# A change to a kernel

A Trainium2 kernel in raw Bass. Each change is traced through the code before it is run; then its result is given, and at the end why.

## The inputs

From the reference program:

~~~python
D_MODEL = 1024
BATCH = 1
SEQ = 256
DEPTH = 1
HEAD_DIM = 64
N_Q_HEADS = D_MODEL // HEAD_DIM
N_KV_HEADS = N_Q_HEADS // 4
Q_PER_KV = N_Q_HEADS // N_KV_HEADS
ATTN_WIDTH = N_Q_HEADS * HEAD_DIM
KV_WIDTH = N_KV_HEADS * HEAD_DIM
WINDOW = 128
ATTN_BLOCK = 128
ROPE_THETA = 10000.0
CONV_WIDTH = D_MODEL
CONV_KERNEL = 3
N_BRANCH = 2
IN_WIDTH = ATTN_WIDTH + 2 * KV_WIDTH + 3 * CONV_WIDTH + N_BRANCH * D_MODEL
N_EXPERTS = 32
TOP_K = 4
D_FF = D_MODEL
SWIGLU_LIMIT = 7.0
SWIGLU_ALPHA = 1.702
MOE_BLOCK = 128
RMS_EPS = 1e-5
kernel_name = "hybrid_swa_shortconv_moe_block"
_drawn_inputs = setup_inputs
def setup_inputs(seed: int = 0) -> dict:
    key = jax.random.key(seed)
    ks = jax.random.split(key, 20)
    f32 = jnp.float32
    nrm = lambda k, shape, s: jax.random.normal(k, shape, f32) * s
    L = DEPTH
    return {
        "x": nrm(ks[0], (BATCH, SEQ, D_MODEL), 1.0),
        "g_mix": 1.0 + nrm(ks[1], (L, D_MODEL), 0.02),
        "w_in": nrm(ks[2], (L, D_MODEL, IN_WIDTH), D_MODEL ** -0.5),
        "b_in": nrm(ks[3], (L, IN_WIDTH), 0.02),
        "sinks": nrm(ks[4], (L, N_Q_HEADS), 0.5),
        "w_conv": nrm(ks[5], (L, CONV_KERNEL, CONV_WIDTH), CONV_KERNEL ** -0.5),
        "w_attn_o": nrm(ks[6], (L, ATTN_WIDTH, D_MODEL), ATTN_WIDTH ** -0.5),
        "w_conv_o": nrm(ks[7], (L, CONV_WIDTH, D_MODEL), CONV_WIDTH ** -0.5),
        "w_out": nrm(ks[8], (L, D_MODEL, D_MODEL), D_MODEL ** -0.5),
        "g_ffn": 1.0 + nrm(ks[9], (L, D_MODEL), 0.02),
        "w_router": nrm(ks[10], (L, D_MODEL, N_EXPERTS), D_MODEL ** -0.5),
        "b_router": nrm(ks[11], (L, N_EXPERTS), 0.01),
        "w_gate": nrm(ks[12], (L, N_EXPERTS, D_MODEL, D_FF), D_MODEL ** -0.5),
        "b_gate": nrm(ks[13], (L, N_EXPERTS, D_FF), 0.02),
        "w_up": nrm(ks[14], (L, N_EXPERTS, D_MODEL, D_FF), D_MODEL ** -0.5),
        "b_up": nrm(ks[15], (L, N_EXPERTS, D_FF), 0.02),
        "w_down": nrm(ks[16], (L, N_EXPERTS, D_FF, D_MODEL), D_FF ** -0.5),
        "b_down": nrm(ks[17], (L, N_EXPERTS, D_MODEL), 0.02),
        "g_final": 1.0 + nrm(ks[18], (D_MODEL,), 0.02),
    }
def setup_inputs(seed=0):
    import zlib
    import numpy as np
    out = dict(_drawn_inputs(seed))
    spreads = {}
    factors = {'sinks': 4.911, 'b_gate': 6.776, 'b_up': 8.0, 'b_down': 6.53, 'g_final': 2.902}
    for name, (base, spread) in spreads.items():
        noise = np.random.default_rng([zlib.crc32(name.encode()), seed]).standard_normal(out[name].shape)
        drawn = base * np.exp(spread * noise) if base else spread * noise
        out[name] = __import__('jax').numpy.asarray(drawn.astype(out[name].dtype))
    for name, factor in factors.items():
        out[name] = (out[name] * factor).astype(out[name].dtype)
    return out
~~~

## The kernel

This version passes the check below. Parts that the changes do not touch are left out, as marked.

~~~python
from contextlib import ExitStack
import concourse.bass as bass
import numpy as np
from concourse import mybir
F32 = mybir.dt.float32
F32R = mybir.dt.float32r
BF16 = mybir.dt.bfloat16
I32 = mybir.dt.int32
U32 = mybir.dt.uint32
ALU = mybir.AluOpType
ACT = mybir.ActivationFunctionType
AX = mybir.AxisListType
P = 128
D = 1024
KB = D // P
T = 256
TT = T // P
HD = 64
NQ = D // HD
NKV = NQ // 4
NE = 32
# ... lines 22 to 24 left out
CW = 64
CAP = 64
NJ = T * TOPK // CAP - 1
NK = T // CAP - 1
NEVER = 999.0
MASKED = -3.0e38
PW = 256
NIN = 6 * NKV + 2
NP1 = NIN + 12
RING1 = 3
RUN = 4
RUNS = KB // RUN
RING = 32 // RUN
# ... lines 38 to 40 left out
UNROLL = 4
# ... lines 42 to 69 left out
class Steps:
    def __init__(self, eng, sem):
        self.eng, self.sem, self.n, self.base = eng, sem, 0, 0
    def link(self, ins):
        ins.then_inc(self.sem, 1)
        self.n += 1
        self.eng.wait_ge(self.sem, self.base + self.n)
    def begin_loop(self, i, per_turn):
        self.at, self.per_turn, self.before = self.n, per_turn, self.base
# ... lines 79 to 83 left out
def hybrid_block(nc, A, out):
    ctx = ExitStack()
    with ctx:
        def sb(name, shape, dt=F32):
            return ctx.enter_context(nc.sbuf_tensor(name, shape, dt))
        def sem(name):
            return ctx.enter_context(nc.semaphore(name))
# ... lines 91 to 93 left out
        xres = sb("xres", [P, TT, D])
        normed_at = -(-nc.sbuf_base // 32) * 32
        normed = sb("normed", [P, TT, D])
# ... lines 97 to 111 stand in the diff
        G = sb("G", [P, TT, CW], BF16)
        tri16 = sb("tri16", [P, 2 * P], BF16)
        pos = sb("pos", [P, TT, NE + 1])
        wgt = sb("wgt", [P, TT, NE + 1])
        Mf = sb("Mf", [P, TT, NE])
# ... lines 117 to 119 left out
        psum = ctx.enter_context(nc.psum_tensor("psum", [P, 8, 512], F32))
# ... lines 121 to 129 left out
        wH, wL = (parts("wH", at_slot(12), [P, 2, 2, KB, P]),
                  parts("wL", at_slot(14), [P, 2, 2, KB, P]))
        mH, mL = parts("mH", mt_at, [P, KB, T]), parts("mL", normed_at, [P, KB, T])
# ... lines 133 to 138 stand in the diff
        vcur = ph1[:, 1024:1152].rearrange("p (a c) -> p a c", a=TT)
        q = ph1[:, 1152:1664].rearrange("p (b t) -> p b t", b=2)
        sm = work[:, 0:1536]
        pT = work[:, 1536:3072].rearrange("p (n q) -> p n q", q=P)
        raw = work[:, 3072:3584].rearrange("p (b t) -> p b t", b=2)
        swp = work[:, 3584:4096].rearrange("p (b t) -> p b t", b=2)
# ... lines 145 to 150 stand in the diff
        gm = work[:, 1024:1536]
        sg = work[:, 1536:2048]
        uc = work[:, 2048:2560]
# ... lines 154 to 160 stand in the diff
        lg = work[:, 4352:4416].rearrange("p (t e) -> p t e", t=TT)
        top8 = work[:, 4416:4432].rearrange("p (t k) -> p t k", t=TT)
        topf = work[:, 4432:4448].rearrange("p (t k) -> p t k", t=TT)
        topw = work[:, 4448:4456].rearrange("p (t k) -> p t k", t=TT)
        tops = work[:, 4456:4458]
        topi = sb("topi", [P, TT, 8], U32)
# ... lines 167 to 172 stand in the diff
        ovE, ovK, ovR = (work[0:NE, 4380 + n * NJ:4380 + (n + 1) * NJ] for n in range(3))
        posO = work[:, 4608:4608 + TT * NJ].rearrange("p (t j) -> p t j", t=TT)
        wgtO = work[:, 4608 + 2 * NJ:4608 + 4 * NJ].rearrange("p (t j) -> p t j", t=TT)
        eid = sb("eid", [1, NJ], I32)
# ... lines 177 to 183 stand in the diff
        x_in, par_in, cst_in, small_in = sem("x_in"), sem("par_in"), sem("cst_in"), sem("small_in")
        picked, pick_ready = sem("picked"), sem("pick_ready")
        bias_in, bias_cut, bias_rest = sem("bias_in"), sem("bias_cut"), sem("bias_rest")
        dve_step, act_step, pool_step = sem("dve_step"), sem("act_step"), sem("pool_step")
        ssq_ready, ms_ready, rstd_ready, normed_ready = (sem("ssq_ready"), sem("ms_ready"), sem("rstd_ready"),
                                                         sem("normed_ready"))
        par_turned, par_ready, x_turned, hT_ready = sem("par_turned"), sem("par_ready"), sem("x_turned"), sem("hT_ready")
        blocks_done = sem("blocks_done")
# ... lines 192 to 198 left out
        cc_ready, u_ready, vcur_ready = sem("cc_ready"), sem("u_ready"), sem("vcur_ready")
        z_ready, gates_ready = sem("z_ready"), sem("gates_ready")
        scores_ready, max_ready, p_ready, exp_ready = (sem("scores_ready"), sem("max_ready"), sem("p_ready"),
# ... lines 202 to 209 stand in the diff
                                                     sem("wT_ready"))
        G_ready, Gw_ready, gathered, xe_ready = sem("G_ready"), sem("Gw_ready"), sem("gathered"), sem("xe_ready")
        gmin_ready, sig_ready, act_ready = sem("gmin_ready"), sem("sig_ready"), sem("act_ready")
        act_turned, aT_ready, S_turned, S_ready, ysb_ready, scattered = (
            sem("act_turned"), sem("aT_ready"), sem("S_turned"), sem("S_ready"), sem("ysb_ready"), sem("scattered"))
        ov_pe, ov_dve = sem("ov_pe"), sem("ov_dve")
        bdn_in = sem("bdn_in")
# ... lines 217 to 295 left out
        def _(pe):
            def bank(b, lo=0, n=512):
                return psum[:, b, lo:lo + n]
            def project_T(b, n, par, src):
                high, low = src
                for m in range(2):
                    pe.wait_ge((wL0_ready, wL1_ready)[m], n + 1)
                    for k in range(KB):
                        for w, x in ((wH, low), (wH, high), (wL, high)):
                            mm = pe.matmul(bank(b, m * T, T), w[:, par, m, k, :], x[:, k, :],
                                           start=(k == 0 and x is low), stop=(k == KB - 1 and w is wL))
                    mm.then_inc(blocks_done, 1)
            def project(b, n, par, src):
# ... lines 309 to 311 left out
                for t in range(TT):
                    for k in range(KB):
                        for x, w in ((low, wH), (high, wH), (high, wL)):
                            mm = pe.matmul(bank(b, t * PW, PW).rearrange("p (m n) -> p m n", m=2),
                                           x[:, k, t * P:(t + 1) * P], w[:, par, :, k, :],
                                           start=(k == 0 and x is low), stop=(k == KB - 1 and w is wL))
                mm.then_inc(blocks_done, 2)
            def turn_normed(done):
                for k in range(KB):
                    for t in range(TT):
                        tr = pe.transpose(bank(3 + k // 2, (k % 2) * T + t * P, P), normed[:, t, k * P:(k + 1) * P], ident)
# ... lines 323 to 330 stand in the diff
            pe.wait_ge(hT_ready, KB)
            project_T(7, 0, 0, (hH, hL))
            project(6, 1, 1, (hH, hL))
            with pe.Fori(0, NKV) as i:
# ... lines 335 to 341 left out
                for m in range(2):
                    mm = pe.matmul(psum[:, 4 + m, :].rearrange("p (h s) -> p h s", h=2), q[:, m, P:2 * P],
# ... lines 344 to 365 left out
                for kb in range(2):
                    for h in range(2):
                        mm = pe.matmul(o[64 * h:64 * h + 64, :, 1, :], vcur[:, kb, :],
# ... lines 369 to 374 left out
            for i in range(NKV):
                for src in ((zH, zL), (aH, aL)):
                    if n >= NIN + 3:
                        pe.wait_ge(branch_read, n - NIN - 2)
                    if i == 0 and src[0] is zH:
                        pe.wait_ge(zL_ready, NKV)
                    elif i == 0:
# ... lines 382 to 402 stand in the diff
            pe.matmul(bank(7, 96, NE), one16, Mb[:, 0, :], start=True, stop=False)
            pe.matmul(bank(7, 96, NE), tr16, Mb[:, 1, :], start=False, stop=True)
            pe.matmul(bank(7, 128, NE), one16, Mb[:, 0, :], start=True, stop=False)
            pe.matmul(bank(7, 128, NE), one16, Mb[:, 1, :], start=False, stop=True).then_inc(ranks_ready, 1)
            def gather(nth):
                pe.wait_ge(G_ready, nth + 1)
                for k in range(KB):
                    for t in range(TT):
                        for part in range(3):
# ... lines 412 to 417 stand in the diff
                        pe.matmul(psum[64 * h:64 * h + 64, b, :], chosen[:, :], bias3[:, bias_of, h * 512:(h + 1) * 512],
                                  start=True, stop=False, tile_position=(0, 64 * h))
                for r in range(first_r, first_r + RUNS):
                    s = phys((c * EP + r) % RING)
                    pe.wait_ge(slot_full[s], uses(c * EP + r))
                    w = ring[:, s, :].rearrange("p (k n) -> p k n", k=RUN)
                    for k2 in range(RUN):
                        k = RUN * (r % RUNS) + k2
                        for h in range(2):
                            mm = pe.matmul(psum[64 * h:64 * h + 64, b, :], src[:, k, :], w[:, k2, h * 512:(h + 1) * 512],
                                           start=(bias_of is None and k == 0), stop=(k == KB - 1),
# ... lines 429 to 436 stand in the diff
                                       ysb[64 * h:64 * h + 64, :], start=False, stop=False, skip_group_check=True,
                                       tile_position=(64 * h, 0))
                mm.then_inc(scattered, 1)
            def turn_weights(j):
                pe.wait_ge(Gw_ready, j + 1)
                for t in range(TT):
                    tr = pe.transpose(bank(4, t * P, P), Gw[:, t, :, :].rearrange("p h c -> p (h c)"), ident)
                tr.then_inc(S_turned, 1)
            def turn_act(j):
                pe.wait_ge(act_ready, j + 1)
# ... lines 447 to 483 stand in the diff
            with pe.If(nov > 0):
                for t in range(TT):
                    pe.transpose(psum[0:NE, 6, t * P:(t + 1) * P], pos[:, t, 0:NE], ident)
                for t in range(TT):
                    mm = pe.matmul(psum[0:NE, 6, 256:257], Mf[:, t, :], cst[:, C_ONE:C_ONE + 1], start=(t == 0),
                                   stop=(t == TT - 1))
                mm.then_inc(ov_pe, 1)
# ... lines 491 to 496 left out
                for t in range(TT):
                    pe.matmul(bank(6, 352 + (2 + t) * NJ, NJ), posT[:, t * P:(t + 1) * P], ovE, start=True, stop=False)
                    mm = pe.matmul(bank(6, 352 + (2 + t) * NJ, NJ), ones[0:NE, :], ovK, start=False, stop=True)
                mm.then_inc(ov_pe, 1)
                with pe.Fori(0, nov) as j:
# ... lines 502 to 507 stand in the diff
                    wide(5, xe, 0, RUNS, uses, 1)
                    turn_act(j + NE)
                    turn_weights(j + NE)
                    pe.wait_ge(aT_ready, j + (NE + 1))
# ... lines 512 to 514 left out
        def _(act_e):
            act_e.dma_start(cst[:, :], A["constants"]).then_inc(cst_in, 16)
# ... lines 517 to 526 stand in the diff
                    nc.scalar.activation(normed[:, t, :], xres[:, t, :], ACT.Square,
                                         accum_out=small[:, col + t:col + t + 1]).then_inc(ssq_ready, 1)
            def split_high(n, s, uses, par, fresh=False):
                act_e.wait_ge(piece_full[s], uses)
                for m in range(2):
                    if not fresh:
                        act_e.wait_ge(blocks_done, n * 2 + (m - 3))
                    nc.scalar.copy(wH[:, par, m, :, :],
                                   slot(s).rearrange("p (k n) -> p k n", k=KB)[:, :, m * P:(m + 1) * P],
                                   ).then_inc(wH_ready, 1)
# ... lines 537 to 559 left out
            with act_e.Fori(0, NKV) as i:
# ... lines 561 to 577 left out
                for t in range(TT):
                    for h in range(4):
                        n, at = t * 4 + h, (h * P, 512 + h * T)[t]
                        s = sm[:, at:at + (t + 1) * P]
                        ins = nc.scalar.activation(s, s, ACT.Exp, bias=small[:, 16 + n:17 + n],
                                                   accum_out=small[:, 24 + n:25 + n])
# ... lines 584 to 587 left out
                for which, b, col, due in ((ga, 0, GA, 7), (gc, 1, GC, 8)):
# ... lines 589 to 594 left out
                    if which is ga:
                        split_high_in_turn(i, 6)
                        act_e.wait_ge(pT_turned, i + 1)
                        nc.scalar.copy(pT[:, 0:4, :].rearrange("p n q -> p (n q)"), psum[:, 3, :]).then_inc(pT_ready, 1)
                        nc.scalar.copy(pT[:, 4:12, :].rearrange("p n q -> p (n q)"),
                                       psum[:, 4:6, :].rearrange("p b n -> p (b n)")).then_inc(pT_ready, 1)
                act_e.wait_ge(o_ready, i + 1)
# ... lines 602 to 608 stand in the diff
                if n == NIN + 6:
                    act_e.wait_ge(bias_rest, 1)
                    nc.scalar.copy(bias3[0:2 * NE, :, :], bias[0:2 * NE]).then_inc(bias_cut, 1)
                if n + 1 < NP1:
                    split_high(n + 1, (n + 1) % RING1, 16 * ((n + 1) // RING1 + 1), (n + 1) % 2)
                i, second = (n - NIN) // 2, (n - NIN) % 2
# ... lines 615 to 637 stand in the diff
                               psum[:, 5, :].rearrange("p (b h c) -> p b h c", b=4, h=2)).then_inc(aT_ready, 1)
            def take_y(used):
                act_e.wait_ge(weights_used, used)
                nc.scalar.copy(ysb, psum[:, 7, :]).then_inc(ysb_ready, 1)
# ... lines 642 to 663 stand in the diff
            act_e.wait_ge(x2_ready, 1)
            square_sums(48)
        @block.vector
        def _(dve):
            v = nc.vector
            steps = Steps(dve, dve_step)
            def ms(col):
                v.tensor_scalar(small[:, col + 2:col + 4], small[:, col:col + 2], 1.0 / D, EPS, ALU.mult,
                                ALU.add).then_inc(ms_ready, 1)
# ... lines 673 to 696 left out
            dve.wait_ge(ssq_ready, 2)
            ms(0)
            dve.wait_ge(rstd_ready, 1)
# ... lines 700 to 706 stand in the diff
                v.scalar_tensor_tensor(hL[:, k, :], psum[:, 3 + k // 2, (k % 2) * T:(k % 2 + 1) * T], g1T[:, k:k + 1],
                                       hH[:, k, :].bitcast(F32), ALU.mult, ALU.subtract).then_inc(hT_ready, 1)
# ... lines 709 to 714 left out
            dve.wait_ge(blocks_done, 4)
            dve.wait_ge(small_in, 16 * 5)
            v.tensor_tensor(V, psum[:, 6, :].rearrange("p (t c) -> p t c", t=TT), bv.unsqueeze(1).broadcast_to([P, TT, PW]),
                            ALU.add).then_inc(bank6_read, 1)
            with dve.Fori(0, NKV) as i:
# ... lines 720 to 742 left out
                for b in range(2):
                    ins = v.scalar_tensor_tensor(u[:, b, 2:T + 2], psum[:, 1, b * T:(b + 1) * T],
# ... lines 745 to 748 left out
                for tap in range(3):
                    for b in range(2):
# ... lines 751 to 753 left out
                        else:
                            ins = v.scalar_tensor_tensor(ycv[:, b, :], u[:, b, tap:tap + T], w, ycv[:, b, :], ALU.mult, ALU.add)
# ... lines 756 to 762 left out
                for b in range(2):
                    ins = v.scalar_tensor_tensor(ycv[:, b, :],
# ... lines 765 to 778 left out
            flat = lambda x: x.rearrange("p m t -> p (m t)")
            for i in range(NKV):
                if i:
                    dve.wait_ge(merged_ready, i)
                for gate, tmp in ((gc, raw), (ga, swp)):
                    split_low(n + 1, None)
                    dve.wait_ge(blocks_done, 2 * (n + 1))
                    v.tensor_tensor(flat(tmp), psum[:, n % 3, :], flat(gate[:, 2 * i:2 * i + 2, :]), ALU.mult).then_inc(branch_read, 1)
                    n += 1
                dve.wait_ge(branch_read, 2 * (i + 1))
                v.tensor_tensor(raw, raw, swp, ALU.add).then_inc(msum_ready, 1)
                dve.wait_ge(mH_ready, i + 1)
                v.tensor_tensor(mL[:, 2 * i:2 * i + 2, :], raw, mH[:, 2 * i:2 * i + 2, :].bitcast(F32),
# ... lines 792 to 799 stand in the diff
                dve.wait_ge(blocks_done, 2 * (n + 1))
# ... lines 801 to 817 stand in the diff
            v.tensor_tensor(topw, top8[:, :, 0:TOPK], top8[:, :, 0:1].broadcast_to([P, TT, TOPK]),
                            ALU.subtract).then_inc(shifted_ready, 1)
# ... lines 820 to 823 left out
            for t in range(TT):
                ins = v.tensor_tensor(onehot[:, t], count_up[:, 0:NE].unsqueeze(1).broadcast_to([P, TOPK, NE]),
                                      topf[:, t, 0:TOPK].unsqueeze(2).broadcast_to([P, TOPK, NE]), ALU.is_equal)
            steps.link(ins)
            for t in range(TT):
# ... lines 829 to 834 stand in the diff
            steps.link(v.tensor_tensor(topw, topw, tops.unsqueeze(2).broadcast_to([P, TT, TOPK]), ALU.mult))
            for t in range(TT):
                ins = v.tensor_tensor(onehot[:, t], onehot[:, t], topw[:, t, :].unsqueeze(2).broadcast_to([P, TOPK, NE]),
                                      ALU.mult)
            steps.link(ins)
# ... lines 840 to 855 stand in the diff
                                          weights[:, t, at], ALU.is_equal, ALU.mult)
                ins.then_inc(Gw_ready, 1)
            def swiglu(j, used):
                dve.wait_ge(weights_used, used + RUNS)
                v.tensor_scalar(uc, psum[:, 4, :], LIMIT, -LIMIT, ALU.min, ALU.max)
                dve.wait_ge(weights_used, used + 2 * RUNS)
# ... lines 862 to 865 left out
                steps.link(v.tensor_copy(small[:, 60:61], small[:, 0:1]))
                v.tensor_tensor(act, uc, sg, ALU.mult).then_inc(act_ready, 1)
# ... lines 868 to 874 stand in the diff
            steps.link(ins)
            steps.link(v.tensor_reduce(small[:, 54:55], more[:, :], AX.X, ALU.add))
            v.tensor_copy(novt[:, :], small[:, 54:55]).then_inc(nov_ready, 1)
            with dve.Fori(0, NE // UNROLL) as it:
                steps.begin_loop(it, UNROLL)
                for c in range(UNROLL):
                    j = it * UNROLL + c
                    one_hot_weights(j, pos, wgt, bass.ds(j, 1))
# ... lines 883 to 888 stand in the diff
                dve.wait_ge(ov_pe, 1)
                v.tensor_copy(posT, psum[0:NE, 6, 0:T])
# ... lines 891 to 893 left out
                v.tensor_reduce(ovn, ovF, AX.X, ALU.add).then_inc(ov_dve, 1)
# ... lines 895 to 903 left out
                v.tensor_copy(small[:, 61:62], small[:, 0:1]).then_inc(ov_dve, 1)
# ... lines 905 to 909 left out
                at0 = steps.n
                with dve.Fori(0, nov) as j:
# ... lines 912 to 917 stand in the diff
            dve.wait_ge(scattered, nov + (NE + 1))
# ... lines 919 to 925 stand in the diff
            for t in range(TT):
                v.scalar_tensor_tensor(normed[:, t, :], xres[:, t, :], small[:, 52 + t:53 + t], gbc[:, :], ALU.mult,
                                       ALU.mult).then_inc(out_ready, 1)
        @block.gpsimd
        def _(pool):
            g = nc.gpsimd
            def rstd(nth, col):
                pool.wait_ge(ms_ready, nth)
# ... lines 934 to 944 left out
            with pool.Fori(0, NKV) as i:
                for c in range(1, 7):
# ... lines 947 to 949 left out
                        g.tensor_copy(vcur, V[:, :, bass.ds(i * HD, HD)]).then_inc(vcur_ready, 1)
                    if c == 5:
# ... lines 952 to 959 stand in the diff
                if n == NIN + 9:
# ... lines 961 to 973 stand in the diff
            pool.wait_ge(pick_ready, 1)
            with pool.Fori(0, NE) as j:
# ... lines 976 to 1000 left out
~~~

## The check

Each version is built for the chip and then run in the instruction-level simulator with its race detector on. The run must end, and the outputs must be finite and agree with the reference within bounds. A version can fail by a data race, a semaphore race, a deadlock, NaN or inf, wrong values, a read of memory that it has not written, or a refusal by the build. The simulator fills memory that was never written with NaN and refuses most reads of bytes that still belong to an earlier tile. The race detector takes semaphore waits and drains, with what follows from them, as order. Queue order serves between TensorE's matmuls and transposes, except in the row-tile case below; on another engine it does not order a compute instruction's write after an earlier compute instruction's read, whatever the distance. It also counts as data races, when nothing orders them, two engines on one PSUM bank and 32-partition quadrant, reads included; two matmuls from different row tiles of one tiling mode into one bank and quadrant; and two Pool instructions in which different Q7 cores both read or both write the same 16 partitions, the cores being counted from each operand's start partition. A wait on an engine's compute instruction covers its earlier compute instructions. Most reads of SBUF or PSUM bytes last written under another tensor's name are refused, padding included.

## Change 1, to the kernel above

~~~diff
--- before.py
+++ after.py
@@ -97,15 +97,16 @@
         ph1_at = -(-nc.sbuf_base // 32) * 32
         h2b = sb("h2b", [P, 3, TT, D], BF16)
         mt_at = -(-nc.sbuf_base // 32) * 32
-        mt = sb("mt", [P, KB, T])
+        sb("mt", [P, KB, T])
         gbc = sb("gbc", [P, D])
         wr = sb("wr", [P, KB, NE])
         bias3 = sb("bias3", [3 * NE, 2, D], BF16)
         pick = sb("pick", [3 * NE, NE], BF16)
         chosen = sb("chosen", [3 * NE, CW], BF16)
         work = sb("work", [P, 5120])
-        params = sb("params", [84, P])
-        parT = sb("parT", [P, 84])
+        xg = sb("xg", [P, 2, TT, KB, 32])
+        params = sb("params", [92, P])
+        parT = sb("parT", [P, 92])
         snk = sb("snk", [P, NQ])
         brt = sb("brt", [P, NE])
         small = sb("small", [P, 64])
@@ -133,6 +134,7 @@
         ga = slot(9).rearrange("p (k t) -> p k t", k=KB)
         gc = slot(10).rearrange("p (k t) -> p k t", k=KB)
         kz = slot(11).rearrange("p (g h t) -> p g h t", g=NKV, h=2)
+        h2k = h2b.rearrange("p a t (k i) -> p a (t k) i", k=KB)
         ph1 = nc.alloc_sbuf_tensor_at("ph1", [P, 3072], F32, offset=ph1_at)
         kT = ph1[:, 0:512].rearrange("p (b t) -> p b t", b=2)
         V = ph1[:, 512:1024].rearrange("p (a c) -> p a c", a=TT)
@@ -145,6 +147,8 @@
         ccs = ph1[:, 1664:2176].rearrange("p (b t) -> p b t", b=2)
         u = work[:, 4096:4096 + 2 * (T + 2)].rearrange("p (b t) -> p b t", b=2)
         ycv = ph1[:, 2176:2688].rearrange("p (b t) -> p b t", b=2)
+        xT = work[:, 0:2048].rearrange("p (k t) -> p k t", k=KB)
+        squares = [work[:, at:at + PW] for at in (2048, 2304, 3584, 3840, 4096, 4352, 4608, 4864)]
         Gw = work[:, 0:256].rearrange("p (t h c) -> p t h c", t=TT, h=2)
         S = work[:, 256:512]
         xe = work[:, 512:1024].rearrange("p (k c) -> p k c", k=KB)
@@ -154,7 +158,7 @@
         act = work[:, 2560:3072]
         act_runs = act.rearrange("p (h i r) -> p h i r", i=P, r=RUN)
         aT = work[:, 3072:3584].rearrange("p (k c) -> p k c", k=KB)
-        bdn = work[0:NE, 2560:3584]
+        bdn = normed[0:NE, 0, :]
         bias = work[0:3 * NE, 0:2048].rearrange("p (m n) -> p m n", m=2)
         ysb = work[:, 3584:4096]
         onehot = work[:, 4096:4352].rearrange("p (t k e) -> p t k e", t=TT, k=TOPK)
@@ -167,6 +171,8 @@
         more = work[:, 4608:4608 + NK * NE]
         bv = ph1[:, 2688:2688 + PW]
         wT = sb("wT", [NE, T])
+        Gr = work[:, 4712:4840].rearrange("p (t c) -> p t c", t=TT)
+        slot_r = work[:, 4840:4904]
         posT = work[0:NE, 4096:4096 + T]
         ovF = work[0:NE, 4360:4360 + NK]
         ovn, ovo = work[0:NE, 4372:4373], work[0:NE, 4373:4374]
@@ -177,7 +183,7 @@
         ident, tri, ones = cst[:, C_ID:C_ID + P], cst[:, C_TRI:C_TRI + P], cst[:, C_ONE:C_ONE + P]
         iota = cst[:, C_IOTA:C_IOTA + CW]
         count_up = cst[:, C_UP:C_UP + CW]
-        g1T, bT, wcT = parT[:, 0:8], parT[:, 8:60], parT[:, 60:84]
+        g1T, bT, wcT, g2T = parT[:, 0:8], parT[:, 8:60], parT[:, 60:84], parT[:, 84:92]
         piece_full = [sem(f"piece_full{s}") for s in range(RING1)]
         slot_full = [sem(f"slot_full{s}") for s in range(RING)]
         weights_used = sem("weights_used")
@@ -202,8 +208,10 @@
                                                        sem("exp_ready"))
         pT_turned, pT_ready, o_ready = sem("pT_turned"), sem("pT_ready"), sem("o_ready")
         branch_read, merged_ready, x1_ready = sem("branch_read"), sem("merged_ready"), sem("x1_ready")
-        h2T_turned, h2T_ready, logits_ready = sem("h2T_turned"), sem("h2T_ready"), sem("logits_ready")
-        part_ready, rest_ready = sem("part_ready"), sem("rest_ready")
+        x1_turned, xT_ready, logits_ready = sem("x1_turned"), sem("xT_ready"), sem("logits_ready")
+        xg_ready, high_ready, rest_ready, mid_ready, low_ready = (sem("xg_ready"), sem("high_ready"), sem("rest_ready"),
+                                                                  sem("mid_ready"), sem("low_ready"))
+        Gr_ready, slot_r_done, slot_r_ready = sem("Gr_ready"), sem("slot_r_done"), sem("slot_r_ready")
         shifted_ready, topexp_ready, M_ready, ranks_ready = (sem("shifted_ready"), sem("topexp_ready"),
                                                              sem("M_ready"), sem("ranks_ready"))
         nov_ready, wgt_ready, wT_turned, wT_ready = (sem("nov_ready"), sem("wgt_ready"), sem("wT_turned"),
@@ -323,8 +331,8 @@
                     if k % 2:
                         tr.then_inc(done, 1)
             pe.wait_ge(cst_in, 16)
-            pe.wait_ge(par_in, 48)
-            pe.transpose(bank(7, 0, 84), params[:, :], ident[0:84, 0:84]).then_inc(par_turned, 1)
+            pe.wait_ge(par_in, 64)
+            pe.transpose(bank(7, 0, 92), params[:, :], ident[0:92, 0:92]).then_inc(par_turned, 1)
             pe.wait_ge(normed_ready, 2)
             turn_normed(x_turned)
             pe.wait_ge(par_ready, 1)
@@ -382,21 +390,36 @@
                         pe.wait_ge(bank6_read, NKV + 1)
                     project_T(n % 3, n, n % 2, src)
                     n += 1
+            def turn_x1(i):
+                pe.wait_ge(x1_ready, i + 1)
+                if i == 3:
+                    pe.wait_ge(xT_ready, 1)
+                for k in range(2):
+                    for t in range(TT):
+                        at = i * PW + k * P
+                        tr = pe.transpose(bank(3 + i % 3, k * T + t * P, P), xres[:, t, at:at + P], ident)
+                tr.then_inc(x1_turned, 1)
+            def route(i):
+                pe.wait_ge(xT_ready, i + 1)
+                for k in range(2 * i, 2 * i + 2):
+                    for t in range(TT):
+                        mm = pe.matmul(bank(7 - t, 0, NE), xT[:, k, t * P:(t + 1) * P], wr[:, k, :],
+                                       start=(k == 0), stop=(k == KB - 1))
+                if i == NKV - 1:
+                    mm.then_inc(logits_ready, 1)
             pe.wait_ge(merged_ready, NKV)
             for i in range(NKV):
                 if i == 3:
                     pe.wait_ge(x1_ready, 1)
                 project(n % 3, n, n % 2, (mH, mL))
                 n += 1
-            pe.wait_ge(normed_ready, 4)
-            turn_normed(h2T_turned)
-            pe.wait_ge(small_in, 16 * 5)
-            pe.wait_ge(h2T_ready, 4)
-            for t in range(TT):
-                for k in range(KB):
-                    mm = pe.matmul(bank(7, t * NE, NE), mt[:, k, t * P:(t + 1) * P], wr[:, k, :],
-                                   start=(k == 0), stop=(k == KB - 1))
-            mm.then_inc(logits_ready, 1)
+                if i >= 2:
+                    route(i - 2)
+                if i >= 1:
+                    turn_x1(i - 1)
+            route(2)
+            turn_x1(3)
+            route(3)
             pe.wait_ge(M_ready, 1)
             one16, tr16 = tri16[:, P:2 * P], tri16[:, 0:P]
             pe.matmul(bank(7, 64, NE), tr16, Mb[:, 0, :], start=True, stop=True)
@@ -412,6 +435,11 @@
                             mm = pe.matmul(bank(6, k * CW, CW), h2b[:, part, t, k * P:(k + 1) * P], G[:, t, :],
                                            start=(t == 0 and part == 0), stop=(t == TT - 1 and part == 2))
                 mm.then_inc(gathered, 1)
+            def spread_r(nth):
+                pe.wait_ge(Gr_ready, nth + 1)
+                for t in range(TT):
+                    mm = pe.matmul(bank(4, 256, CW), ones, Gr[:, t, :], start=(t == 0), stop=(t == TT - 1))
+                mm.then_inc(slot_r_done, 1)
             def wide(b, src, c, first_r, uses, bias_of):
                 if bias_of is not None:
                     for h in range(2):
@@ -429,8 +457,8 @@
                                            tile_position=(0, 64 * h))
                     mm.then_inc(weights_used, 1)
             def scatter(nth, chunk):
-                pe.wait_ge(ysb_ready, chunk + 1)
-                pe.wait_ge(S_ready, chunk + 1)
+                pe.wait_ge(ysb_ready, chunk)
+                pe.wait_ge(S_ready, chunk)
                 for t in range(TT):
                     for h in range(2):
                         mm = pe.matmul(bank(2 * t + h), S[64 * h:64 * h + 64, t * P:(t + 1) * P],
@@ -447,37 +475,49 @@
                 for b in range(4):
                     tr = pe.transpose(bank(5, b * P, P), act_runs[:, b // RUN, :, b % RUN], ident)
                 tr.then_inc(act_turned, 1)
-            pe.wait_ge(part_ready, 3)
-            pe.wait_ge(h2T_ready, 4)
+            def spread_down_bias():
+                pe.wait_ge(wgt_ready, 1)
+                for t in range(TT):
+                    tr = pe.transpose(bank(6, t * P, P)[0:NE], wgt[:, t, 0:NE], ident)
+                tr.then_inc(wT_turned, 1)
+                pe.wait_ge(wT_ready, 1)
+                pe.wait_ge(bdn_in, 16)
+                pe.wait_ge(x1_ready, NKV)
+                for t in range(TT):
+                    for h in range(2):
+                        mm = pe.matmul(bank(2 * t + h), wT[:, t * P:(t + 1) * P], bdn[:, h * 512:(h + 1) * 512], start=True,
+                                       stop=False, skip_group_check=True)
+                mm.then_inc(scattered, 1)
+            def expert(j, c, uses):
+                pe.wait_ge(xe_ready, j + 1)
+                pe.wait_ge(picked, j + 1)
+                if j is not first_expert:
+                    pe.wait_ge(S_ready, j)
+                wide(4, xe, c, 0, uses, 0)
+                wide(5, xe, c, RUNS, uses, 1)
+                if j is first_expert:
+                    spread_down_bias()
+                else:
+                    scatter(j, j)
+                gather(j + 1)
+                turn_act(j)
+                turn_weights(j)
+                spread_r(j + 1)
+                pe.wait_ge(aT_ready, j + 1)
+                wide(7, aT, c, 2 * RUNS, uses, None)
+            pe.wait_ge(low_ready, NKV)
             gather(0)
-            pe.wait_ge(wgt_ready, 1)
-            for t in range(TT):
-                tr = pe.transpose(psum[0:NE, 5, t * P:(t + 1) * P], wgt[:, t, 0:NE], ident)
-            tr.then_inc(wT_turned, 1)
-            pe.wait_ge(wT_ready, 1)
-            pe.wait_ge(bdn_in, 16)
-            pe.wait_ge(x1_ready, NKV)
-            for t in range(TT):
-                for h in range(2):
-                    pe.matmul(bank(2 * t + h), wT[:, t * P:(t + 1) * P], bdn[:, h * 512:(h + 1) * 512], start=True,
-                              stop=False, skip_group_check=True)
             pe.wait_ge(bias_rest, 2)
-            with pe.Fori(0, NE // UNROLL) as it:
+            spread_r(0)
+            first_expert = 0
+            for c in range(UNROLL):
+                expert(c, c, lambda p: 16 * (p // RING + 1))
+            first_expert = None
+            with pe.Fori(1, NE // UNROLL) as it:
                 def uses(p):
                     return it * (16 * UNROLL * EP // RING) + 16 * (p // RING + 1)
                 for c in range(UNROLL):
-                    j = it * UNROLL + c
-                    pe.wait_ge(xe_ready, j + 1)
-                    pe.wait_ge(S_ready, j + 1)
-                    pe.wait_ge(picked, j + 1)
-                    wide(4, xe, c, 0, uses, 0)
-                    wide(5, xe, c, RUNS, uses, 1)
-                    scatter(j, j)
-                    gather(j + 1)
-                    turn_act(j)
-                    turn_weights(j)
-                    pe.wait_ge(aT_ready, j + 1)
-                    wide(7, aT, c, 2 * RUNS, uses, None)
+                    expert(it * UNROLL + c, c, uses)
             scatter(NE, NE)
             pe.wait_ge(nov_ready, 1)
             nov = pe.value_load(novt[0:1, 0:1], min_val=0, max_val=NJ)
@@ -502,6 +542,7 @@
                     def uses(p):
                         return j * 16 + 16 * (NE * EP // RING + 1)
                     gather(j + (NE + 1))
+                    spread_r(j + (NE + 1))
                     pe.wait_ge(xe_ready, j + (NE + 2))
                     pe.wait_ge(picked, j + (NE + 1))
                     wide(4, xe, 0, 0, uses, 0)
@@ -517,10 +558,11 @@
             act_e.dma_start(params[0:8, :], A["g_mix"][0].rearrange("(r c) -> r c", c=P)).then_inc(par_in, 16)
             act_e.dma_start(params[8:60, :], A["b_in"][0].rearrange("(r c) -> r c", c=P)).then_inc(par_in, 16)
             act_e.dma_start(params[60:84, :], A["w_conv"][0].rearrange("j (r c) -> (j r) c", c=P)).then_inc(par_in, 16)
+            act_e.dma_start(params[84:92, :], A["g_ffn"][0].rearrange("(r c) -> r c", c=P)).then_inc(par_in, 16)
             act_e.dma_start(bv, A["b_in"][0:1, VCOL * PW:(VCOL + 1) * PW].partition_broadcast(P)).then_inc(small_in, 16)
             act_e.dma_start(snk[:, :], A["sinks"][0:1, :].partition_broadcast(P)).then_inc(small_in, 16)
             act_e.dma_start(gbc[:, :], A["g_ffn"][0:1, :].partition_broadcast(P)).then_inc(small_in, 16)
-            act_e.dma_start(wr[:, :, :], A["w_router"][0].rearrange("(p k) e -> p k e", p=P)).then_inc(small_in, 16)
+            act_e.dma_start(wr[:, :, :], A["w_router"][0].rearrange("(k p) e -> p k e", p=P)).then_inc(small_in, 16)
             act_e.dma_start(brt[:, :], A["b_router"][0:1, :].partition_broadcast(P)).then_inc(small_in, 16)
             def square_sums(col):
                 for t in range(TT):
@@ -602,7 +644,7 @@
                 nc.scalar.copy(aH[:, bass.ds(i * 2, 2), :].rearrange("p m t -> p (m t)"),
                                psum[:, 6, :]).then_inc(aH_ready, 1)
                 act_e.wait_ge(u_ready, i + 1)
-            for n in range(NIN, NP1):
+            for n in range(NIN, NIN + 2 * NKV):
                 if n == NIN + 2:
                     act_e.wait_ge(bias_in, 16 * 6)
                     nc.scalar.copy(bias3[:, :, :], bias).then_inc(bias_cut, 1)
@@ -615,23 +657,36 @@
                 if second and i < NKV:
                     act_e.wait_ge(msum_ready, i + 1)
                     nc.scalar.copy(mH[:, 2 * i:2 * i + 2, :], raw).then_inc(mH_ready, 1)
-            act_e.wait_ge(merged_ready, NKV)
+            def cut_high(i):
+                act_e.wait_ge(xg_ready, i + 1)
+                at = slice(32 * i, 32 * i + 32)
+                nc.scalar.copy(h2k[:, 0, :, at], xg[:, i % 2].rearrange("p t k i -> p (t k) i")).then_inc(high_ready, 1)
+            def cut_mid(i):
+                act_e.wait_ge(rest_ready, i + 1)
+                at = slice(32 * i, 32 * i + 32)
+                nc.scalar.copy(h2k[:, 1, :, at], xg[:, i % 2].rearrange("p t k i -> p (t k) i")).then_inc(mid_ready, 1)
+            def copy_r(nth):
+                act_e.wait_ge(slot_r_done, nth + 1)
+                nc.scalar.copy(slot_r, psum[:, 4, 256:256 + CW]).then_inc(slot_r_ready, 1)
+            for i in range(NKV):
+                if i < NKV - 1:
+                    n = NIN + 2 * NKV + i
+                    split_high(n + 1, (n + 1) % RING1, 16 * ((n + 1) // RING1 + 1), (n + 1) % 2)
+                act_e.wait_ge(x1_ready, i + 1)
+                for t in range(TT):
+                    nc.scalar.activation(squares[TT * i + t], xres[:, t, i * PW:(i + 1) * PW], ACT.Square,
+                                         accum_out=small[:, 12 + 4 * t + i:13 + 4 * t + i]).then_inc(ssq_ready, 1)
+                cut_high(i)
+                if i < NKV - 1:
+                    act_e.wait_ge(x1_turned, i + 1)
+                    nc.scalar.copy(xT[:, 2 * i:2 * i + 2, :].rearrange("p k t -> p (k t)"),
+                                   psum[:, 3 + i % 3, :]).then_inc(xT_ready, 1)
+                cut_mid(i)
+            act_e.wait_ge(blocks_done, 2 * NP1)
             act_e.dma_start(bdn, A["b_down"][0]).then_inc(bdn_in, 16)
-            act_e.wait_ge(x1_ready, NKV)
-            square_sums(6)
-            act_e.wait_ge(normed_ready, 4)
-            for b in range(4):
-                act_e.wait_ge(h2T_turned, b + 1)
-                nc.scalar.copy(mt[:, 2 * b:2 * b + 2, :].rearrange("p k t -> p (k t)"), psum[:, 3 + b, :]).then_inc(h2T_ready, 1)
-            nc.scalar.copy(h2b[:, 0, :, :], normed[:, :, :]).then_inc(part_ready, 1)
             act_e.dma_start(gbc[:, :], A["g_final"].rearrange("(a d) -> a d", a=1).partition_broadcast(P)).then_inc(gfin_in, 16)
             act_e.wait_ge(shifted_ready, 1)
             nc.scalar.activation(topw, topw, ACT.Exp).then_inc(topexp_ready, 1)
-            act_e.wait_ge(rest_ready, 1)
-            nc.scalar.copy(h2b[:, 1, :, :], normed[:, :, :]).then_inc(part_ready, 1)
-            def take_gathered(nth):
-                act_e.wait_ge(gathered, nth + 1)
-                nc.scalar.copy(xe.rearrange("p k c -> p (k c)"), psum[:, 6, :]).then_inc(xe_ready, 1)
             def take_act(j):
                 act_e.wait_ge(act_turned, j + 1)
                 nc.scalar.copy(aT.rearrange("p (h b) c -> p b h c", h=2),
@@ -642,22 +697,21 @@
             def squash(j):
                 act_e.wait_ge(gmin_ready, j + 1)
                 nc.scalar.activation(sg, gm, ACT.Sigmoid, scale=ALPHA).then_inc(sig_ready, 1)
-            act_e.wait_ge(ysb_ready, 1)
-            take_gathered(0)
+            copy_r(0)
             act_e.wait_ge(wT_turned, 1)
-            nc.scalar.copy(wT[:, :], psum[0:NE, 5, 0:256]).then_inc(wT_ready, 1)
+            nc.scalar.copy(wT[:, :], psum[0:NE, 6, 0:256]).then_inc(wT_ready, 1)
             with act_e.Fori(0, NE // UNROLL) as it:
                 for c in range(UNROLL):
                     j = it * UNROLL + c
                     squash(j)
-                    take_gathered(j + 1)
                     take_act(j)
+                    copy_r(j + 1)
                     take_y(it * (UNROLL * EP) + (c + 1) * EP)
             act_e.wait_ge(nov_ready, 1)
             nov = act_e.value_load(novt[0:1, 0:1], min_val=0, max_val=NJ)
             with act_e.If(nov > 0):
                 with act_e.Fori(0, nov) as j:
-                    take_gathered(j + (NE + 1))
+                    copy_r(j + (NE + 1))
                     squash(j + NE)
                     take_act(j + NE)
                     take_y(j * EP + (NE + 1) * EP)
@@ -700,7 +754,7 @@
             for t in range(TT):
                 v.tensor_scalar(normed[:, t, :], xres[:, t, :], small[:, 4 + t:5 + t], None, ALU.mult).then_inc(normed_ready, 1)
             dve.wait_ge(par_turned, 1)
-            v.tensor_copy(parT[:, :], psum[:, 7, 0:84]).then_inc(par_ready, 1)
+            v.tensor_copy(parT[:, :], psum[:, 7, 0:92]).then_inc(par_ready, 1)
             dve.wait_ge(par_ready, 1)
             for k in range(KB):
                 dve.wait_ge(hH_ready, 2 * (k // 2) + 2)
@@ -792,8 +846,22 @@
                                 ALU.subtract).then_inc(merged_ready, 1)
             dve.wait_ge(merged_ready, NKV)
             dve.wait_ge(bias_rest, 2)
-            v.memset(S, 0.0).then_inc(S_ready, 1)
-            v.memset(ysb, 0.0).then_inc(ysb_ready, 1)
+            v.tensor_tensor(wr[:, :, :], wr[:, :, :], g2T.unsqueeze(2).broadcast_to([P, KB, NE]), ALU.mult)
+            def scale_x1(i):
+                if i >= 2:
+                    dve.wait_ge(low_ready, i - 1)
+                dve.wait_ge(x1_ready, i + 1)
+                for t in range(TT):
+                    at = slice(i * PW, (i + 1) * PW)
+                    ins = v.tensor_tensor(xg[:, i % 2, t].rearrange("p k i -> p i k"),
+                                          xres[:, t, at].rearrange("p (i k) -> p i k", k=KB),
+                                          gbc[:, at].rearrange("p (i k) -> p i k", k=KB), ALU.mult)
+                ins.then_inc(xg_ready, 1)
+            def rest_of(i):
+                dve.wait_ge(high_ready, i + 1)
+                dve.wait_ge(xg_ready, i + 1)
+                flat = xg[:, i % 2].rearrange("p t k i -> p (t k) i")
+                v.tensor_tensor(flat, flat, h2k[:, 0, :, 32 * i:32 * i + 32], ALU.subtract).then_inc(rest_ready, 1)
             for i in range(NKV):
                 if n + 1 < NP1:
                     split_low(n + 1, None)
@@ -801,17 +869,21 @@
                 xs = xres[:, :, i * PW:(i + 1) * PW]
                 v.tensor_tensor(xs, psum[:, n % 3, :].rearrange("p (t c) -> p t c", t=TT), xs, ALU.add).then_inc(x1_ready, 1)
                 n += 1
-            dve.wait_ge(ssq_ready, 4)
+                scale_x1(i)
+                if i < NKV - 1:
+                    rest_of(i)
+            dve.wait_ge(x1_turned, NKV)
+            v.tensor_copy(xT[:, 6:8, :].rearrange("p k t -> p (k t)"), psum[:, 3, :]).then_inc(xT_ready, 1)
+            dve.wait_ge(ssq_ready, 2 + 2 * NKV)
+            steps.link(v.tensor_reduce(small[:, 6:8], small[:, 12:20].rearrange("p (t i) -> p t i", t=TT), AX.X, ALU.add))
             ms(6)
+            rest_of(NKV - 1)
             dve.wait_ge(rstd_ready, 2)
-            by_run = lambda a: a.rearrange("p (i k) -> p i k", k=KB)
+            dve.wait_ge(logits_ready, 1)
             for t in range(TT):
-                turned = normed[:, t, :].rearrange("p (k i) -> p i k", k=KB)
-                v.scalar_tensor_tensor(turned, by_run(xres[:, t, :]), small[:, 10 + t:11 + t], by_run(gbc[:, :]), ALU.mult,
-                                       ALU.mult).then_inc(normed_ready, 1)
-            dve.wait_ge(logits_ready, 1)
-            steps.link(v.tensor_tensor(lg, psum[:, 7, 0:2 * NE].rearrange("p (t e) -> p t e", t=TT),
-                                       brt[:, :].unsqueeze(1).broadcast_to([P, TT, NE]), ALU.add))
+                ins = v.scalar_tensor_tensor(lg[:, t, :], psum[:, 7 - t, 0:NE], small[:, 10 + t:11 + t], brt[:, :], ALU.mult,
+                                             ALU.add)
+            steps.link(ins)
             for t in range(TT):
                 ins = v.max(top8[:, t, :], lg[:, t, :])
             steps.link(ins)
@@ -829,6 +901,22 @@
                 ins = v.tensor_reduce(Mf[:, t, :], onehot[:, t].rearrange("p k e -> p e k"), AX.X, ALU.add)
             steps.link(ins)
             v.tensor_copy(Mb[:, :, :], Mf[:, :, :]).then_inc(M_ready, 1)
+            dve.wait_ge(ranks_ready, 1)
+            steps.link(v.scalar_tensor_tensor(pos[:, :, 0:NE], psum[:, 7, 64:128].rearrange("p (t e) -> p t e", t=TT),
+                                              -NEVER, Mf[:, :, :], ALU.add, ALU.mult))
+            steps.link(v.tensor_scalar(pos[:, :, 0:NE], pos[:, :, 0:NE], NEVER, None, ALU.add))
+            def one_hot(nth, table, at):
+                if not isinstance(nth, int):
+                    dve.wait_ge(gathered, nth)
+                for t in range(TT):
+                    ins = v.tensor_scalar(G[:, t, :], iota, table[:, t, at], None, ALU.is_equal)
+                ins.then_inc(G_ready, 1)
+                if not isinstance(nth, int):
+                    dve.wait_ge(slot_r_done, nth)
+                for t in range(TT):
+                    ins = v.tensor_scalar(Gr[:, t, :], iota, table[:, t, at], small[:, 10 + t:11 + t], ALU.is_equal, ALU.mult)
+                ins.then_inc(Gr_ready, 1)
+            one_hot(0, pos, slice(0, 1))
             dve.wait_ge(topexp_ready, 1)
             steps.link(v.tensor_reduce(tops, topw, AX.X, ALU.add))
             steps.link(v.reciprocal(tops, tops))
@@ -840,16 +928,6 @@
             for t in range(TT):
                 ins = v.tensor_reduce(wgt[:, t, 0:NE], onehot[:, t].rearrange("p k e -> p e k"), AX.X, ALU.add)
             ins.then_inc(wgt_ready, 1)
-            dve.wait_ge(ranks_ready, 1)
-            steps.link(v.scalar_tensor_tensor(pos[:, :, 0:NE], psum[:, 7, 64:128].rearrange("p (t e) -> p t e", t=TT),
-                                              -NEVER, Mf[:, :, :], ALU.add, ALU.mult))
-            steps.link(v.tensor_scalar(pos[:, :, 0:NE], pos[:, :, 0:NE], NEVER, None, ALU.add))
-            def one_hot(nth, table, at):
-                if not isinstance(nth, int):
-                    dve.wait_ge(gathered, nth)
-                for t in range(TT):
-                    ins = v.tensor_scalar(G[:, t, :], iota, table[:, t, at], None, ALU.is_equal)
-                ins.then_inc(G_ready, 1)
             def one_hot_weights(j, table, weights, at):
                 for t in range(TT):
                     ins = v.tensor_scalar(Gw[:, t, :, :], iota.unsqueeze(1).broadcast_to([P, 2, CW]), table[:, t, at],
@@ -868,7 +946,12 @@
             def take_weights(j):
                 dve.wait_ge(S_turned, j + 1)
                 v.tensor_copy(S, psum[:, 4, 0:256]).then_inc(S_ready, 1)
-            one_hot(0, pos, slice(0, 1))
+            def take_xe(nth):
+                dve.wait_ge(gathered, nth + 1)
+                dve.wait_ge(slot_r_ready, nth + 1)
+                v.tensor_tensor(xe, psum[:, 6, :].rearrange("p (k c) -> p k c", k=KB),
+                                slot_r.unsqueeze(1).broadcast_to([P, KB, CW]), ALU.mult).then_inc(xe_ready, 1)
+            take_xe(0)
             steps.link(v.tensor_copy(cnt[:, :], psum[:, 7, 128:128 + NE]))
             for k in range(NK):
                 ins = v.tensor_scalar(more[:, k * NE:(k + 1) * NE], cnt[:, :], float((k + 1) * CAP), None, ALU.is_gt)
@@ -883,6 +966,7 @@
                     one_hot(j + 1, pos, bass.ds(j + 1, 1))
                     swiglu(j, it * (UNROLL * EP) + c * EP)
                     take_weights(j)
+                    take_xe(j + 1)
                 steps.end_loop(NE // UNROLL)
             nov = dve.value_load(novt[0:1, 0:1], min_val=0, max_val=NJ)
             with dve.If(nov > 0):
@@ -912,6 +996,7 @@
                     steps.begin_loop(j, 1)
                     one_hot(j + (NE + 1), posO, bass.ds(j, 1))
                     one_hot_weights(j + NE, posO, wgtO, bass.ds(j, 1))
+                    take_xe(j + (NE + 1))
                     swiglu(j + NE, j * EP + NE * EP)
                     take_weights(j + NE)
                     steps.base = steps.before
@@ -919,7 +1004,7 @@
             for t in range(TT):
                 ins = v.tensor_tensor(xres[:, t, :], psum[:, 2 * t:2 * t + 2, :].rearrange("p h n -> p (h n)"), xres[:, t, :], ALU.add)
             ins.then_inc(x2_ready, 1)
-            dve.wait_ge(ssq_ready, 6)
+            dve.wait_ge(ssq_ready, 2 + 2 * NKV + 2)
             ms(48)
             dve.wait_ge(rstd_ready, 3)
             dve.wait_ge(gfin_in, 16)
@@ -952,8 +1037,15 @@
                         pool.wait_ge(zH_ready, i + 1)
                         g.tensor_tensor(zL[:, bass.ds(i * 2, 2), :], ycv, zH[:, bass.ds(i * 2, 2), :].bitcast(F32),
                                         ALU.subtract).then_inc(zL_ready, 1)
+            def low_of(i):
+                pool.wait_ge(mid_ready, i + 1)
+                at = slice(32 * i, 32 * i + 32)
+                g.tensor_tensor(h2k[:, 2, :, at], xg[:, i % 2].rearrange("p t k i -> p (t k) i"), h2k[:, 1, :, at],
+                                ALU.subtract).then_inc(low_ready, 1)
             for n in range(NIN + 1, NP1):
                 split_low(n, n % RING1, n % 2)
+                if n > NIN + 2 * NKV + 1:
+                    low_of(n - NIN - 2 * NKV - 2)
                 if n == NIN + 4:
                     pool.wait_ge(bias_cut, 1)
                     g.tensor_tensor(bias[0:2 * NE], bias[0:2 * NE], bias3[0:2 * NE, :, :], ALU.subtract).then_inc(bias_rest, 1)
@@ -961,13 +1053,9 @@
                     pool.wait_ge(bias_cut, 2)
                     pool.wait_ge(bias_rest, 1)
                     g.tensor_tensor(bias3[0:NE, :, :], bias[0:NE], bias3[0:NE, :, :], ALU.subtract).then_inc(bias_rest, 1)
+            low_of(NKV - 2)
             rstd(2, 6)
-            pool.wait_ge(part_ready, 1)
-            pool.wait_ge(h2T_turned, 4)
-            g.tensor_tensor(normed[:, :, :], normed[:, :, :], h2b[:, 0, :, :], ALU.subtract).then_inc(rest_ready, 1)
-            pool.wait_ge(part_ready, 2)
-            pool.wait_ge(rest_ready, 1)
-            g.tensor_tensor(h2b[:, 2, :, :], normed[:, :, :], h2b[:, 1, :, :], ALU.subtract).then_inc(part_ready, 1)
+            low_of(NKV - 1)
             def choose(e, nth):
                 pool.wait_ge(gathered, nth)
                 g.tensor_copy(chosen[:, :], pick[:, bass.ds(e, 1)].broadcast_to([3 * NE, CW])).then_inc(picked, 1)
~~~

### Trace

1. Hunks in order.
- Allocation: `mt` loses its name; new `xg` [P,2,TT,KB,32]; `params`, `parT` grow to 92.
- `h2k` view of `h2b`; `xT` = work 0:2048; eight `squares` in work; `bdn` moves to `normed[0:NE,0,:]`; `Gr` work 4712:4840; `slot_r` 4840:4904; `g2T`.
- Semaphores: `x1_turned`, `xT_ready`, `xg_ready`, `high_ready`, `mid_ready`, `low_ready`, `Gr_ready`, `slot_r_done`, `slot_r_ready`.
- PE: `par_in` 64; `turn_x1` (banks 3..5), `route` (banks 7, 6); `spread_r` (bank 4); `scatter` waits lowered by one; `spread_down_bias` (bank 6, banks 0..3); first four experts unrolled.
- ACT: `g_ffn` DMA, `wr` layout, split loop shortened, per-block squares, cuts, `xT` copies, `copy_r`; `take_gathered` removed.
- DVE: memsets removed, `wr` scaled in place, `scale_x1`, `rest_of`, logits scaled by rstd, `one_hot` moved, `take_xe`.
- Pool: `low_of` replaces two subtractions.

2. Indices. NIN = 26, NP1 = 38. The last projection loop runs n = 34..37, banks n % 3 = 1, 2, 0, 1. `blocks_done` ends at 76 = `2 * NP1`. ACT's old loop split n+1 up to 37; the new loops split up to 34, then 35, 36, 37. `par_in` has four DMAs, 64. `ssq_ready`: 2 + 8 = 10, then 12 at the end. These agree.

3. Is the in-place write of `wr` ordered before the router? The new line `v.tensor_tensor(wr, wr, g2T...)` carries no increment. `small_in` 80 was waited by DVE earlier. `route(0)` waits `xT_ready` 1, from ACT's copy, which follows `act_e.wait_ge(x1_ready, 1)`. That increment sits on a later DVE instruction, and a wait on an engine's compute instruction covers its earlier compute instructions. Ordered.

4. `turn_x1` and the PSUM banks.
- i=0 bank 3, i=1 bank 4, i=2 bank 5, i=3 bank 3 again after `pe.wait_ge(xT_ready, 1)`, which covers ACT's read of bank 3.
- PE order: project34, project35, turn0, project36, route0, turn1, project37, route1, turn2, route2, turn3, route3.
- Deadlock test: ACT i=0 splits 35 first, then waits `x1_turned` 1, which needs project35, whose weights are already split. ACT i=1 splits 36, then waits `x1_turned` 2, which follows project36 and route0 (`xT_ready` 1, given). ACT i=2 splits 37 and waits turn2, after route1 (`xT_ready` 2, given). No cycle among these.
- `xT_ready` 4 comes from DVE after `x1_turned` 4; turn3 follows route2, which waited `xT_ready` 3, so the increments arrive in order.
- `route` uses bank 7 for t=0 and bank 6 for t=1, so two open groups never share a bank. The Trainium skill, "PSUM — Partial Sum Buffer", says a first matmul clears the bits of its own bank only; transposes into 3..5 leave both groups alone.

5. `xT` and `squares` over older work data. `xT` overwrites `bias` (0:2048); DVE waits `bias_rest` 2 before x1, so Pool's and ACT's reads of `bias` are covered through `x1_ready`. `squares` at 3584 overlay `swp`, last read by DVE before `msum_ready`; covered the same way. Later writes over squares (`lg` 4352, `onehot` 4096, `Gr` 4712) follow `dve.wait_ge(ssq_ready, 10)`. Closed.

6. `xg` double buffer. `scale_x1(2)` waits `low_ready` 1, `scale_x1(3)` waits 2. Pool: n = 36 gives `low_of(0)`, n = 37 `low_of(1)`, then `low_of(2)`, `rstd(2, 6)`, `low_of(3)`. Chain for i: `xg_ready` → `cut_high` → `high_ready` → `rest_of` → `rest_ready` → `cut_mid` → `mid_ready` → `low_of`.
- DVE i=1 calls `split_low(36)`, which presumably needs ACT's split 36; ACT reaches it after `cut_mid(0)`, needing `rest_of(0)`, done in DVE i=0. The body of `split_low` is left out.
- `ms(6)` precedes `rest_of(3)`; `rstd(2, 6)` precedes `low_of(3)`; ACT's `cut_high(3)` precedes `cut_mid(3)`. No cycle.

7. `small[:, 12:20]`. ACT writes column 12 + 4t + i: 12..19; the reduce view "(t i)" matches. Columns 16.. held attention maxima read by ACT as bias; those reads lie before `o_ready` and the projections, covered through `x1_ready`. The reduce is linked before `ms(6)`.

8. `bdn` in `normed`, whose bytes `mL` also holds. The DMA waits `blocks_done` 76, after the last read of `mL`. The DMA writes under the name `normed` and PE reads it under that name after `bdn_in`. The final `square_sums(48)` writes `normed` after `x2_ready`. `h2b` is written in full under its own name by the cuts and `low_of`: 4 blocks × 32 columns per k. Fine.

9. Logits and ranks. DVE reads banks 7 and 6 after `logits_ready`; rank matmuls wait `M_ready`, later than those reads. `gather(0)` into bank 6 waits `G_ready` 1, also later.

10. Bank 4 with `spread_r`. `spread_r(0)` writes bank 4, columns 256:320. ACT `copy_r(0)` reads it. `wide(4)` of expert 0 waits `xe_ready` 1, from `take_xe(0)`, which waited `slot_r_ready` 1: ordered.
In expert j: `turn_weights(j)` writes bank 4, 0:256, and increments `S_turned`. The next PE call is `spread_r(j + 1)`, writing bank 4, 256:320, after only `Gr_ready` j+2. DVE order per expert: `one_hot_weights(j)`, `one_hot(j+1)` (gives `Gr_ready` j+2), `swiglu(j)`, `take_weights(j)`. So `Gr_ready` is already met.
Does anything keep `take_weights(j)`, `v.tensor_copy(S, psum[:, 4, 0:256])`, apart from the `spread_r` matmuls? It waits `S_turned` j+1 only. That increment sits on the transposes, before `spread_r`. `spread_r` waits nothing that follows `take_weights`. The DVE read and the PE write are unordered, on bank 4, all four quadrants. The same skill page states that a different address in the same bank and quadrant still collides. No printed line closes this; j=0 already has it.
A second pair: ACT `copy_r(j+1)` reads bank 4 after `slot_r_done`, with DVE `take_weights(j)` reading bank 4 and no wait between them. Reads count as well.

11. Bank 6 in expert 0. `spread_down_bias` transposes into bank 6 after `xe_ready` 1, so `take_xe(0)` has read it; `gather(1)` follows `wT_ready`. Ordered. `spread_down_bias` writes bank 3 after DVE's copy, covered by `wgt_ready`.

12. Removed memsets. `scatter(1,1)` waits `ysb_ready` 1 and `S_ready` 1, both from expert 0. `scattered` gets 1 + 31 + 1 = 33 = NE + 1. Counts hold.

13. Overflow loop. `spread_r` writes bank 4 after `gather`; earlier scatter waited `S_ready`. `copy_r` and `take_xe` precede `wide(4)`. It comes after step 10 in any case.

14. Weighing. Steps 2 to 9, 11 and 12 close on printed waits. Growth in SBUF is about 4 KiB and the total cannot be formed. Step 10 leaves PE's `spread_r(1)` write and DVE's `take_weights(0)` read on bank 4 without order, independent of timing, and ACT's `copy_r(1)` adds a second conflict. The forecast is a PSUM bank data race in the first expert.

Verdict before the run: it fails with a data race (chance of passing: 6 in 100).

### Result

The version failed with a data race.

~~~text
PsumBankConflict: PSUM bank conflict (core 0): DVE READ(psum) and the earlier PE WRITE(psum) both use PSUM bank 4, partitions 0-31, and nothing orders them: the earlier instruction is PE instruction #2114 and engine DVE is only synchronized with PE instructions through #2112.
Prior Instruction I-1791 :  PE Matmult out=[dt.float32@psum_set+2304:[[4096, 128], [1, 64]]] in=[dt.float32@work_set+4776:[[5120, 128], [1, 64]], dt.float32@cst_set+256:[[1442, 128], [1, 128]]] start_tensor_calc=False stop_tensor_calc=True tile_size=(128, 128) tile_position=(0, 0)  update:S[slot_r_done]++1
Current Instruction I-3879 : DVE TensorCopy wait:S[S_turned]>=R[DVE_tmp_3842] out=[dt.float32@work_set+256:[[5120, 128], [1, 256]]] in=[dt.float32@psum_set+2048:[[4096, 128], [1, 256]]]  update:S[S_ready]++1
~~~

## Trying a fix

Step 10 found this fault. The prior `Matmult` updating `slot_r_done` is `spread_r(1)`; the current `TensorCopy` waiting on `S_turned` is `take_weights(0)`. DVE knows PE only through #2112, not #2114. A repair can order bank 4's users. Bank 6 has a sibling: the overflow transposes never wait for `take_xe(NE)`.

~~~diff
--- before.py
+++ after.py
@@ -503,4 +503,5 @@
                 turn_act(j)
                 turn_weights(j)
+                pe.wait_ge(S_ready, j + 1)
                 spread_r(j + 1)
                 pe.wait_ge(aT_ready, j + 1)
@@ -523,4 +524,5 @@
             nov = pe.value_load(novt[0:1, 0:1], min_val=0, max_val=NJ)
             with pe.If(nov > 0):
+                pe.wait_ge(xe_ready, NE + 1)
                 for t in range(TT):
                     pe.transpose(psum[0:NE, 6, t * P:(t + 1) * P], pos[:, t, 0:NE], ident)
~~~

`take_weights(j)` raises `S_ready` to j + 1 and needs only the transposes before the new wait, so no cycle arises. `copy_r(j + 1)` follows `slot_r_done`, hence also that DVE read. `xe_ready` reaches 33 = `NE + 1` after the main loop whatever `nov` is, so the second wait ends. Left-out overflow lines, or values that the first race hid, could still fail; the counts favour a pass. Chance of passing: 82 in 100.

The patched version passed the check.

The run confirms the patched build and that the bank 4 race is gone; it was not run on a chip. The `S_ready` wait cures the fault and also orders `copy_r(j + 1)` after `take_weights(j)`. It gives up the overlap of `spread_r(j + 1)` with that copy. The hunk with `xe_ready` mends a gap that the printed lines show, but no run tested it alone, and no result shows that `nov` exceeded 0.

## Why change 1 failed

The rule is in the Trainium skill, "PSUM — Partial Sum Buffer": two engines on one bank and quadrant collide even at disjoint columns, so the guard goes by bank and quadrant, not by address. In the earlier kernel the next bank 4 write in the expert loop, `wide(4, ...)`, stood behind a wait on `S_ready`.

On a chip an overlap raises `PSUM_COLLISION` and the reader mostly gets wrong data, here in `S` (not run).

The trace in hindsight. Step 10 decided it, and the run bears it out.

The message prints no expert index; j = 0 is the first expert in which the pair occurs, so it is likely the reported instance. The second pair of step 10, `copy_r(j + 1)` against `take_weights(j)`, was not reported; the patched version orders it through `slot_r_done`.

Step 6 rested on the left-out body of `split_low`, so step 14 said too much in counting it among the steps that close on printed waits. Step 13 rested, for later overflow trips, on left-out lines. Step 13 also did not look at the bank 6 transposes that open the overflow block. The build accepted the space that step 14 could not total, and the patched version keeps the `xg` chain without deadlock in the simulator.

To carry over. When a change places a new matmul output in free columns of a PSUM bank already in use, list every other engine's access to that bank and quadrant and find, for each, what orders it before or after the new matmul. A semaphore on an earlier TensorE instruction does not keep a reader apart from the matmuls issued after it.
